# A change to a kernel

A Trainium2 kernel in Tile. Each change is traced through the code before it is run; then its result is given, and at the end why.

## The inputs

From the reference program:

~~~python
D_MODEL = 2048
BATCH = 1
SEQ = 256
DEPTH = 2
GRID_W = 64
CTX_LEN = 256
EPS = 1e-6
CONV_W = 4
CONV_LEFT = 2
LRU_WIDTH = D_MODEL // 2
LRU_BLOCKS = 16
LRU_BLOCK = LRU_WIDTH // LRU_BLOCKS
LRU_C = 8.0
HEAD_DIM = 128
ATT_HEADS = D_MODEL // 256
ATT_KV_HEADS = 2
ATT_GROUP = ATT_HEADS // ATT_KV_HEADS
ATT_WIDTH = ATT_HEADS * HEAD_DIM
KV_WIDTH = ATT_KV_HEADS * HEAD_DIM
WINDOW = 128
ATT_BLOCK = 128
ROPE_THETA = 10000.0
SSD_WIDTH = D_MODEL // 2
SSD_HEAD_DIM = 64
SSD_HEADS = SSD_WIDTH // SSD_HEAD_DIM
SSD_GROUPS = 2
SSD_HPG = SSD_HEADS // SSD_GROUPS
SSD_STATE = 128
SSD_CHUNK = 128
SSD_BC = SSD_GROUPS * SSD_STATE
SSD_CONV_CH = SSD_WIDTH + 2 * SSD_BC
MIX_WIDTH = LRU_WIDTH + ATT_WIDTH + SSD_WIDTH
IN_SIZES = (LRU_WIDTH, LRU_WIDTH, ATT_WIDTH, KV_WIDTH, KV_WIDTH, ATT_WIDTH, SSD_CONV_CH, SSD_WIDTH, SSD_HEADS)
IN_WIDTH = sum(IN_SIZES)
kernel_name = "hybrid_lru_swa_ssd_dit_prefix"
~~~

The reference program's inputs, by name, type and shape:

~~~text
x: float32 [1, 256, 2048]
c: float32 [1, 2048]
ctx: float32 [1, 256, 2048]
c_ctx: float32 [2048]
norm_w: float32 [2, 2048]
ada_w: float32 [2, 2048, 6144]
ada_b: float32 [2, 6144]
w_in: float32 [2, 2048, 7184]
lru_conv_w: float32 [2, 4, 1024]
lru_conv_b: float32 [2, 1024]
lru_ga_w: float32 [2, 2, 16, 64, 64]
lru_ga_b: float32 [2, 2, 1024]
lru_gx_w: float32 [2, 2, 16, 64, 64]
lru_gx_b: float32 [2, 2, 1024]
lru_lambda: float32 [2, 2, 1024]
att_q_norm: float32 [2, 128]
att_k_norm: float32 [2, 128]
att_sink: float32 [2, 8]
ssd_conv_w: float32 [2, 4, 1536]
ssd_conv_b: float32 [2, 1536]
ssd_dt_bias: float32 [2, 2, 16]
ssd_A_log: float32 [2, 2, 16]
ssd_D: float32 [2, 16]
ssd_norm_w: float32 [2, 1024]
w_out: float32 [2, 3072, 2048]
~~~

## The kernel

This version passes the check below. Parts that the changes do not touch are left out, as marked.

~~~python
from contextlib import ExitStack
import numpy as np
import concourse.bass as bass
import concourse.tile as tile
from concourse import mybir
F32 = mybir.dt.float32
F32R = mybir.dt.float32r
AF = mybir.ActivationFunctionType
ALU = mybir.AluOpType
AX = mybir.AxisListType
P = 128
D = 2048
KT = D // P
S = 256
C = 256
T = C + S
DEPTH = 2
EPS = 1e-6
W = 1024
NH = 8
NEG = -1e30
OFF = {"lx": 0, "lg": 1024, "q": 2048, "k": 3072, "v": 3328, "ag": 3584,
       "x": 4608, "B": 5632, "C": 5888, "z": 6144}
DT_OFF = 7168
HEAD = [("B", 0), ("B", 1), ("C", 0), ("C", 1), ("x", 0), ("x", 1), ("x", 2)]
BODY = [("x", i) for i in range(3, 8)]
# ... lines 27 to 32 left out
W_BLOCKS = [(k, ct) for k in range(KT) for ct in HEAD] + [(k, ct) for ct in BODY for k in range(KT)]
NW = len(W_BLOCKS) // 8
CTX_COLS = {"B", "x", "lx", "k", "v"}
OUT_PARTS = (0, 2, 1)
PARAMS = {}
_n = 0
for _name, _w in [("ada_b", 48), ("norm_w", 16), ("lcw", 32), ("lcb", 8), ("gab", 16), ("gxb", 16),
                  ("lam", 16), ("scw", 48), ("scb", 12), ("snw", 8), ("qn", 1), ("kn", 1), ("Drep", 8),
                  ("dtb", 32), ("alog", 32), ("sink", 8)]:
    PARAMS[_name] = (_n, _w)
    _n += _w
NP_ = _n
CONSTS = {}
_n = 0
for _name, _w in [("ident", 128), ("rot", 128), ("trif", 128), ("trir", 128), ("mf", 128), ("mr", 128),
                  ("ones", 128), ("cos", 256), ("sin", 256)]:
    CONSTS[_name] = (_n, _w)
    _n += _w
NC_ = _n
SHARED = {}
for _tag, _bufs, _roles in [
        ("raw", 3, ("raw",)),
        ("ta", 4, ("lt0", "lt1", "prob", "xch", "xcl", "ar1")),
        ("tb", 3, ("ltl", "cv", "qw", "v", "sq")),
        ("tc", 3, ("lh0", "lh1", "ao", "xs", "stage", "ar2")),
        ("td", 4, ("xc", "la2", "lgt", "agt", "cth", "diag", "dts", "xw", "dtraw", "rt1", "awsb")),
        ("te", 1, ("rb", "ptch")),
        ("t4", 3, ("BT", "CT", "Btok", "vh", "vl", "ptlh", "ar0")),
        ("bc", 2, ("bc", "dtw", "kh0", "kh1")),
        ("ee", 2, ("ee", "kl0", "kl1", "ar4")),
        ("H", 3, ("H", "ptll", "ptcl", "ar3")),
        ("bd", 2, ("bdh", "bdl", "qh", "ql")),
        ("sm", 6, ("spe", "sps", "spq", "dtr", "dtz", "dta", "acsT", "asb", "condt", "cond", "ea", "nlam"))]:
    for _r in _roles:
        SHARED[_r] = (_tag, _bufs)
HB = 3
class Kernel:
    def __init__(self, ctx, tc, a, out):
        self.tc, self.nc, self.a, self.out = tc, tc.nc, a, out
        def pool(name, **kw):
            return ctx.enter_context(tc.tile_pool(name=name, bufs=1, **kw))
        self.clock, self.tasks, self.seq = 0.0, [], 0
        self.sb = pool("sb")
        self.ps = pool("ps", space=bass.MemoryType.PSUM)
        self.dr = pool("dr", space=bass.MemoryType.DRAM)
        self.n = 0
    def t(self, shape, role, bufs=1, dt=F32):
        self.n += 1
        tag, bufs = SHARED.get(role, (role, bufs))
        return self.sb.tile(shape, dt, tag=tag, name=f"{role}_{self.n}", bufs=bufs)
    def mx(self):
        self.n += 1
        return self.ps.tile([P, 512], F32, tag="mx", name=f"mx_{self.n}", bufs=4)
    def acc(self):
        self.n += 1
        return self.ps.tile([P, 512], F32, tag="acc", name=f"acc_{self.n}", bufs=3)
    def mm(self, out, lhsT, rhs, start=True, stop=True, pos=None, side=1, transpose=False):
        n = rhs.shape[-1] if len(rhs.shape) == 2 else rhs.shape[1] * rhs.shape[2]
        if transpose:
            self.nc.tensor.transpose(out=out, in_=lhsT, identity=rhs)
            self.clock += 0.11
            return
        kw = {} if pos is None else {"tile_position": pos}
        self.nc.tensor.matmul(out=out, lhsT=lhsT, rhs=rhs, start=start, stop=stop, **kw)
        passes = 1 if rhs.dtype == F32R else 4
        self.clock += passes * max(n / 2400 + 0.0025, 0.0533) / side
    def spawn(self, gen):
        self.seq += 1
        self._step([0.0, self.seq, gen, None])
    def _step(self, task):
        try:
            d = next(task[2])
        except StopIteration:
            return
        if callable(d):
            task[0], task[3] = self.clock, d
        else:
            task[0], task[3] = self.clock + d, None
        self.tasks.append(task)
    def pump(self):
        while True:
            due = [t for t in self.tasks if t[0] <= self.clock and (t[3] is None or t[3]())]
            if not due:
                return
            t = min(due, key=lambda t: (t[0], t[1]))
            self.tasks.remove(t)
            self._step(t)
    def drain(self, until):
        while not until():
            due = [t for t in self.tasks if t[3] is None or t[3]()]
            t = min(due, key=lambda t: (t[0], t[1]))
            self.tasks.remove(t)
            self.clock = max(self.clock, t[0])
            self._step(t)
    def dram(self, shape, name):
        self.n += 1
        return self.dr.tile(shape, F32, tag=f"{name}_{self.n}", name=f"{name}_{self.n}", bufs=1)
    def par(self, name, i, n=1):
        o, w = PARAMS[name]
        assert i + n <= w
        return self.prm[:, o + i:o + i + n]
    def con(self, name):
        o, w = CONSTS[name]
        return self.cst[:, o:o + w]
    def blocks(self, src, n_tiles):
        nc = self.nc
        for i in range(n_tiles):
            raw = self.t([P, 8, P], "raw")
            nc.sync.dma_start(out=raw, in_=src[i].rearrange("p (b c) -> p b c", b=8))
            for h in range(2):
                hi = self.t([P, 4, P], "hi", HB, F32R)
                lo = self.t([P, 4, P], "lo", HB, F32R)
                part = raw[:, 4 * h:4 * h + 4]
                nc.scalar.activation(out=hi, in_=part, func=AF.Copy)
                nc.vector.tensor_tensor(out=lo, in0=part, in1=hi.bitcast(F32), op=ALU.subtract)
                for b in range(4):
                    yield hi[:, b], lo[:, b]
    def mm3(self, acc, block, uh, ul, start, stop):
        hi, lo = block
        self.mm(acc, hi, uh, start, False)
        self.mm(acc, hi, ul, False, False)
        self.mm(acc, lo, uh, False, stop)
    def setup(self):
        nc = self.nc
        self.cst = self.t([P, NC_], "cst", 1)
        nc.sync.dma_start(out=self.cst, in_=self.a["consts"])
        cond = self.t([P, KT, 2], "cond", 1)
        nc.sync.dma_start(out=cond, in_=self.a["cond"].rearrange("p (k c) -> p k c", c=2))
        self.cond = self.t([P, KT, 32], "cond32", 1)
        nc.vector.memset(self.cond, 0.0)
        th = self.t([P, KT, 2], "condt", 1)
        nc.scalar.activation(out=th, in_=cond, func=AF.Tanh, scale=0.5)
        nc.vector.scalar_tensor_tensor(out=th, in0=th, scalar=1.0, in1=cond, op0=ALU.add, op1=ALU.mult)
        nc.vector.tensor_scalar(out=self.cond[:, :, 0:2], in0=th, scalar1=0.5, scalar2=None, op0=ALU.mult)
        self.eps = {}
        for name, v in (("d", EPS), ("w", EPS), ("h", P * EPS), ("s", 2e-35)):
            e = self.t([P, 1], f"eps{name}", 1)
            nc.vector.memset(e, v)
            self.eps[name] = e
    def params(self, l):
        nc = self.nc
        prm = self.t([P, NP_], "prm", 2)
        nc.sync.dma_start(out=prm, in_=self.a["params"][l])
        return prm
    def ada_rows(self, first, xs, us):
        nc = self.nc
        mod, b0 = self.mods[0], PARAMS["ada_b"][0]
        places = ["ar0"] * 3 + ["ar1"] * 4 + ["ar2"] * 3 + ["ar3"] * 3 + ["ar4"] * 2
        rows, n = [], 0
        while len(rows) < 128:
            role = places[n % len(places)]
            w = 2 if role == "ar0" else 1
            rows.append((role, w))
            rows += [None] * (w - 1)
            n += 1
        for q in range(8):
            acc = self.ada_acc()
            for k in range(KT):
                at = rows[16 * q + k]
                if at is not None:
                    role, w = at
                    raw = self.t([P, w, 512], role)
                    src = self.a["ada0"][q, k // 2].rearrange("p (r c) -> p r c", r=2)
                    nc.sync.dma_start(out=raw, in_=src[:, k % 2:k % 2 + w])
                    row = 0
                else:
                    row = 1
                for g in range(4):
                    self.mm(acc[32 * g:32 * g + 32, 0:P], self.cond[:, k], raw[:, row, g * P:(g + 1) * P],
                            k == 0, k == KT - 1, pos=(0, 32 * g), side=3.2)
                if k < KT - 1:
                    yield
            sb = self.t([P, P], "asb")
            nc.vector.tensor_copy(out=sb, in_=acc[:, 0:P])
            tp = self.ada_acc()
            self.mm(tp[:, 0:P], sb, self.con("ident"), transpose=True)
            for g in range(4):
                c = (g % 2) * KT + 2 * q + g // 2
                nc.vector.tensor_scalar(out=mod[:, c], in0=tp[:, 32 * g:32 * g + 2],
                                        scalar1=self.prms[0][:, b0 + c:b0 + c + 1], scalar2=None, op0=ALU.add)
            if q == 0:
                first()
            us += [self.make_u(k, xs, self.rbs, mod) for k in (2 * q, 2 * q + 1)]
            yield
    def ada_acc(self):
        self.n += 1
        return self.ps.tile([P, 512], F32, tag="ada", name=f"ada_{self.n}", bufs=1)
    def ada_wide(self):
        nc = self.nc
        for w in range(4):
            l, part = (0, 2) if w == 0 else (1, w - 1)
            acc = self.ada_acc()
            for k in range(KT):
                for h in range(2):
                    raw = self.t([P, 2, 512], "araw", 1)
                    nc.sync.dma_start(out=raw, in_=self.a["adaw"][w, 2 * k + h].rearrange("p (r c) -> p r c", r=2))
                    yield self.ada_gap
                    for r in range(2):
                        g = 2 * h + r
                        self.mm(acc[32 * g:32 * g + 32], self.cond[:, k], raw[:, r], k == 0, k == KT - 1,
                                pos=(0, 32 * g), side=3.7)
            sb = self.t([P, 512], "awsb")
            nc.scalar.activation(out=sb, in_=acc, func=AF.Copy)
            yield 2.0
            tp = self.ada_acc()
            for b in range(4):
                self.mm(tp[:, b * P:(b + 1) * P], sb[:, b * P:(b + 1) * P], self.con("ident"), transpose=True)
            o = PARAMS["ada_b"][0] + KT * part
            nc.vector.tensor_tensor(
                out=self.mods[l][:, KT * part:KT * part + KT].rearrange("p (g b) c -> p g b c", g=4),
                in0=tp.rearrange("p (b g x) -> p g b x", b=4, g=4)[:, :, :, 0:2],
                in1=self.prms[l][:, o:o + KT].rearrange("p (g b) -> p g b", g=4)[:, :, :, None]
                .to_broadcast([P, 4, 4, 2]), op=ALU.add)
            self.ada_done += 1
    def rstd_rows(self, acc, width, n, eps, wait=2.0):
        nc = self.nc
        nt = width // P
        ss = self.mx()
        for j in range(nt):
            self.mm(ss[:, j:j + 1], acc[:, j * P:(j + 1) * P], self.con("ones")[:, 0:1])
        r = self.t([P, 4], "rs", 3)
        nc.scalar.activation(out=r[:, :nt], in_=ss[:, :nt], func=AF.Sqrt, scale=1.0 / n, bias=eps)
        nc.vector.reciprocal(out=r[:, :nt], in_=r[:, :nt])
        dg = self.t([P, 4, P], "diag")
        nc.vector.tensor_tensor(out=dg[:, :nt], in0=self.con("ident")[:, None, :].to_broadcast([P, nt, P]),
                                in1=r[:, :nt, None].to_broadcast([P, nt, P]), op=ALU.mult)
        yield wait
        rb = self.mx()
        self.mm(rb[:, :width], self.con("ones"), dg[:, :nt])
        self.rb = rb
    def sumsq(self, x, first):
        nc = self.nc
        w = x.shape[-1]
        if first:
            self.ssq = self.t([P, 512], "ssq", 1)
            nc.scalar.activation(out=self.ssq[:, :w], in_=x, func=AF.Square)
        else:
            sq = self.t([P, 512], "sq", 2)
            nc.scalar.activation(out=sq[:, :w], in_=x, func=AF.Square)
            nc.gpsimd.tensor_tensor(out=self.ssq[:, :w], in0=self.ssq[:, :w], in1=sq[:, :w], op=ALU.add)
    def u_tile(self, shape=(P, 512)):
        return self.t(list(shape), "u", 32, F32R)
    def split(self, src, w):
        nc = self.nc
        hi, lo = self.u_tile(), self.u_tile()
        nc.scalar.activation(out=hi[:, :w], in_=src, func=AF.Copy)
        nc.vector.tensor_tensor(out=lo[:, :w], in0=src, in1=hi[:, :w].bitcast(F32), op=ALU.subtract)
        return hi, lo
    def make_u(self, k, xs, rb, mod):
        nc = self.nc
        x = xs[k // 8][:, k % 8]
        g = self.t([P, 2], "gain", 2)
        nc.vector.scalar_tensor_tensor(out=g, in0=mod[:, KT + k], scalar=1.0,
                                       in1=self.par("norm_w", k).to_broadcast([P, 2]), op0=ALU.add, op1=ALU.mult)
        v = self.t([P, 512], "v", 2)
        hi, lo = self.u_tile(), self.u_tile()
        for c, s in ((1, slice(0, C)), (0, slice(C, T))):
            nc.vector.scalar_tensor_tensor(out=v[:, s], in0=rb[:, s], scalar=g[:, c:c + 1], in1=x[:, s],
                                           op0=ALU.mult, op1=ALU.mult)
            sh = mod[:, k, c:c + 1]
            nc.scalar.activation(out=hi[:, s], in_=v[:, s], func=AF.Identity, bias=sh)
            nc.vector.scalar_tensor_tensor(out=lo[:, s], in0=v[:, s], scalar=sh, in1=hi[:, s].bitcast(F32),
                                           op0=ALU.add, op1=ALU.subtract)
        return hi, lo
    def conv(self, dst, px, w, b, segs):
        nc = self.nc
        nc.scalar.activation(out=dst, in_=px, func=AF.Identity, scale=w(2), bias=b)
        d = dst.rearrange("p (s t) -> p s t", s=segs)
        x = px.rearrange("p (s t) -> p s t", s=segs)
        n = d.shape[-1]
        for tap, lo, hi in ((0, 2, n), (1, 1, n), (3, 0, n - 1)):
            sh = tap - 2
            nc.vector.scalar_tensor_tensor(out=d[:, :, lo:hi], in0=x[:, :, lo + sh:hi + sh], scalar=w(tap),
                                           in1=d[:, :, lo:hi], op0=ALU.mult, op1=ALU.add)
    def ssd_begin(self, l):
        nc = self.nc
        self.scw = self.t([P, 60], "scwh", 1)
        o = PARAMS["scw"][0]
        nc.vector.tensor_scalar(out=self.scw, in0=self.prm[:, o:o + 60], scalar1=0.5, scalar2=None, op0=ALU.mult)
        self.BT = self.t([P, 2, 512], "BT", 1)
        self.CT = self.t([P, 2, 512], "CT", 1)
        self.Btok = self.t([P, 4, 256], "Btok", 1)
        self.Xtok = self.t([P, 4, W], "X", 2)
        self.Y = self.t([P, 8, 512], "X", 2)
    def ssd_conv(self, i, px, dst, t0):
        nc = self.nc
        v = self.t([P, 512], "cv", 2)[:, t0:]
        th = self.t([P, 512], "cth", 1)[:, t0:]
        segs = 1 if t0 else 2
        self.conv(v, px, lambda tap: self.scw[:, tap * 12 + i:tap * 12 + i + 1], self.scw[:, 48 + i:49 + i], segs)
        nc.scalar.activation(out=th, in_=v, func=AF.Tanh)
        nc.vector.scalar_tensor_tensor(out=dst, in0=th, scalar=1.0, in1=v, op0=ALU.add, op1=ALU.mult)
    def tok_major(self, src, dst):
        nc = self.nc
        tp = self.mx()
        for c in range(4):
            self.mm(tp[:, c * P:(c + 1) * P], src[:, c * P:(c + 1) * P], self.con("ident"), transpose=True)
        nc.scalar.activation(out=dst, in_=tp.rearrange("p (c t) -> p c t", c=4), func=AF.Copy)
    def ssd_in(self, l, kind, i, px, t0):
        nc = self.nc
# ... lines 333 to 339 left out
        else:
            xs = self.t([P, 512], "xs")
            self.ssd_conv(i, px, xs, 0)
            s = C if l else 0
            nc.gpsimd.tensor_scalar(out=self.Y[:, i, s:], in0=xs[:, s:], scalar1=self.par("Drep", i), scalar2=None,
                                    op0=ALU.mult)
            yield 6.0
            self.tok_major(xs, self.Xtok[:, :, i * P:(i + 1) * P])
        self.ssd_ready += 1
    def dt_weights(self, l):
        nc = self.nc
        raw = self.t([P, KT, 16], "dtraw", 1)
        nc.sync.dma_start(out=raw, in_=self.a["wdt"][l].rearrange("p (k c) -> p k c", c=16))
        wds = []
        for i in range(2):
            wd = self.t([P, 352], "dtw", dt=F32R)
            nc.vector.memset(wd[:, 256:].bitcast(F32), 0.0)
            w2 = wd[:, :256].rearrange("p (k c) -> p k c", c=32)
            part = raw[:, 8 * i:8 * i + 8]
            nc.scalar.activation(out=w2[:, :, 0:16], in_=part, func=AF.Copy)
            nc.vector.tensor_tensor(out=w2[:, :, 16:32], in0=part, in1=w2[:, :, 0:16].bitcast(F32), op=ALU.subtract)
            wds.append(wd)
        return wds
    def ssd_dt(self, l, us, wds):
        nc = self.nc
        acc = self.ada_acc()
        for k in range(KT):
            lhsT = wds[k // 8][:, 32 * (k % 8):32 * (k % 8) + P]
            self.mm(acc, lhsT, us[k][0], k == 0, False)
            self.mm(acc, lhsT, us[k][1], False, k == KT - 1)
            self.pump()
        dts = self.t([32, 512], "dts", 1)
        nc.scalar.activation(out=dts, in_=acc[0:32], func=AF.Copy)
        self.spawn(self.ssd_dt2(dts))
    def ssd_dt2(self, dts):
        nc = self.nc
        yield 2.0
        tp = self.mx()
        for c in range(4):
            self.mm(tp[:, 32 * c:32 * c + 32], dts[:, c * P:(c + 1) * P], self.con("ident")[0:32, 0:32], transpose=True)
        dr = self.t([P, 4, 32], "dtr", 1)
        nc.scalar.activation(out=dr, in_=tp[:, 0:P].rearrange("p (c h) -> p c h", c=4), func=AF.Copy)
        z = self.t([P, 2, 4, 16], "dtz", 1)
        nc.vector.tensor_tensor(out=z[:, 0], in0=dr[:, :, 0:16], in1=dr[:, :, 16:32], op=ALU.add)
        for d in (1, 0):
            b = self.par("dtb", 16 * d, 16)[:, None, :].to_broadcast([P, 4, 16])
            nc.vector.tensor_tensor(out=z[:, d], in0=z[:, 0], in1=b, op=ALU.add)
        zf = z.rearrange("p d c h -> p (d c h)")
        self.dt = self.softplus(zf, P, "dt")
        ea = self.t([P, 32], "ea", 1)
        nc.scalar.activation(out=ea, in_=self.par("alog", 0, 32), func=AF.Exp)
        dta = self.t([P, P], "dta", 1)
        v4 = lambda x: x.rearrange("p (d c h) -> p d c h", d=2, c=4)
        for d in range(2):
            nc.vector.scalar_tensor_tensor(out=v4(dta)[:, d], in0=v4(self.dt)[:, d], scalar=-1.0,
                                           in1=ea[:, None, 16 * d:16 * d + 16].to_broadcast([P, 4, 16]),
                                           op0=ALU.mult, op1=ALU.mult)
        yield 12.0
        pc = self.mx()
        for d, tri in enumerate(("trif", "trir")):
            self.mm(pc[:, 64 * d:64 * d + 64], self.con(tri), dta[:, 64 * d:64 * d + 64])
        self.mm(pc[:, P:2 * P], self.con("ones"), dta)
        pt = self.mx()
        for d, tri in enumerate(("trif", "trir")):
            self.mm(pt[64 * d:64 * d + 64, 0:P], dta[:, 64 * d:64 * d + 64], self.con(tri), pos=(0, 64 * d))
        self.acs = self.t([P, P], "acs", 1)
        nc.vector.tensor_copy(out=self.acs, in_=pc[:, 0:P])
        self.dec = self.t([P, P], "dec", 1)
        nc.scalar.activation(out=self.dec, in_=pc[:, P:2 * P], func=AF.Exp)
        self.wst = self.t([P, P], "wst", 1)
        nc.vector.tensor_tensor(out=self.wst, in0=pc[:, P:2 * P], in1=self.acs, op=ALU.subtract)
        nc.scalar.activation(out=self.wst, in_=self.wst, func=AF.Exp)
# ... lines 412 to 437 left out
    def ssd_core(self, l):
        yield lambda: self.ssd_ready == 13
        ends = []
        for d, order in enumerate(((0, 1, 2, 3), (1, 0, 3, 2))):
            for g in range(2):
                H = [None]
                for n, c in enumerate(order):
                    for step in ("state", "y0", "y1"):
                        if step == "state":
                            if n == 3:
                                continue
                            ends.append(self.ssd_state(d, g, c, H))
                        elif l == 0 or c >= 2:
                            ends.append(self.ssd_y(d, g, c, int(step[1]), H, n == 0))
                        else:
                            continue
                        yield self.core_gap
                        if len(ends) > 1:
                            ends.pop(0)()
                    if n < 3:
                        H = self.H_next
        yield self.core_gap
        ends.pop(0)()
        self.core_done = True
# ... lines 462 to 465 left out
        xw = self.t([P, 8, 64], "xw")
# ... lines 467 to 469 left out
        def end():
            st = self.mx()
            self.mm(st, self.Btok[:, c, g * P:(g + 1) * P], xw.rearrange("p h q -> p (h q)"))
            hn = self.t([P, 512], "H")
            if H[0] is None:
                nc.vector.tensor_copy(out=hn, in_=st)
            else:
                nc.vector.tensor_tensor(out=h3(hn), in0=h3(H[0]),
                                        in1=self.dec[:, col:col + 8, None].to_broadcast([P, 8, 64]), op=ALU.mult)
                nc.vector.tensor_tensor(out=hn, in0=st, in1=hn, op=ALU.add)
            nxt[0] = hn
# ... lines 481 to 491 left out
        cbm = self.cbm
# ... lines 493 to 508 left out
        def end():
            yp = self.mx()
            for j in range(4):
                o = yp[64 * (j % 2):64 * (j % 2) + 64, (j // 2) * P:(j // 2 + 1) * P]
                pos = (0, 64 * (j % 2))
                self.mm(o, xd[:, j], e[:, j], True, first, pos=pos, side=2)
                if not first:
                    hc = (hh * 4 + j) * 64
                    self.mm(o, H[0][:, hc:hc + 64], bc[:, j], False, True, pos=pos, side=2)
            yv = self.Y[:, h0 // 2:h0 // 2 + 2, c * P:(c + 1) * P]
            nc.vector.tensor_tensor(out=yv, in0=yp[:, 0:256].rearrange("p (m t) -> p m t", m=2), in1=yv, op=ALU.add)
# ... lines 520 to 522 left out
        th = self.t([P, 512], "cth")[:, t0:]
# ... lines 524 to 540 left out
    def lru_begin(self, l):
        nc = self.nc
        o = PARAMS["lam"][0]
        ng = self.t([P, 16], "nlam", 1)
        nc.vector.tensor_scalar(out=ng, in0=self.prm[:, o:o + 16], scalar1=-1.0, scalar2=None, op0=ALU.mult)
        sp = self.softplus(ng, 16, "lsp")
        self.s4 = self.t([P, 16], "s4", 1)
        nc.vector.tensor_scalar(out=self.s4, in0=sp, scalar1=-4.0, scalar2=None, op0=ALU.mult)
        self.gb = self.t([P, 32], "gbh", 1)
        o = PARAMS["gab"][0]
        nc.vector.tensor_scalar(out=self.gb, in0=self.prm[:, o:o + 32], scalar1=0.5, scalar2=None, op0=ALU.mult)
        self.bdh, self.bdl = self.t([P, 4, P], "bdh", dt=F32R), self.t([P, 4, P], "bdl", dt=F32R)
        nc.gpsimd.memset(self.bdh.bitcast(F32), 0.0)
        nc.gpsimd.memset(self.bdl.bitcast(F32), 0.0)
        self.lruD = self.dram([8, P, 512], "lruD")
# ... lines 556 to 564 left out
        xc = self.t([P, 512], "xc")
# ... lines 566 to 606 left out
    def lru_g(self, l, m, pg, t0):
        nc = self.nc
        th = self.t([P, 512], "lgt", 1)[:, t0:]
        nc.scalar.activation(out=th, in_=pg, func=AF.Tanh, scale=0.5)
        nc.vector.scalar_tensor_tensor(out=th, in0=th, scalar=1.0, in1=pg, op0=ALU.add, op1=ALU.mult)
        yield lambda: m in self.lru_h
        h = self.lru_h.pop(m)[:, t0:]
        nc.vector.scalar_tensor_tensor(out=h, in0=h, scalar=0.5, in1=th, op0=ALU.mult, op1=ALU.mult)
        nc.sync.dma_start(out=self.lruD[m, :, t0:], in_=h)
        if m == 7:
            self.parts_done.add(0)
    def att_begin(self, l):
        self.kT = {}
        self.vh, self.vl = self.t([P, 4, 256], "vh", dt=F32R), self.t([P, 4, 256], "vl", dt=F32R)
        self.attD = self.dram([8, P, 512], "attD")
    def rope(self, dst, src):
        nc = self.nc
        rp = self.mx()
        self.mm(rp[:, 0:S], self.con("rot"), src)
        t1 = self.t([P, S], "rt1", 1)
        nc.vector.tensor_tensor(out=t1, in0=rp[:, 0:S], in1=self.con("sin"), op=ALU.mult)
        nc.gpsimd.tensor_tensor(out=dst, in0=src, in1=self.con("cos"), op=ALU.mult)
        nc.gpsimd.tensor_tensor(out=dst, in0=dst, in1=t1, op=ALU.add)
# ... lines 630 to 646 left out
    def att_v(self, l, i, pv):
        nc = self.nc
        v = self.t([P, 512], "qw", 2)
        nc.scalar.activation(out=v, in_=pv, func=AF.Copy)
        yield 1.5
        tp = self.mx()
        for c in range(4):
            self.mm(tp[:, c * P:(c + 1) * P], v[:, c * P:(c + 1) * P], self.con("ident"), transpose=True)
        src = tp.rearrange("p (c t) -> p c t", c=4)
        o = slice(i * P, (i + 1) * P)
        nc.scalar.activation(out=self.vh[:, :, o], in_=src, func=AF.Copy)
        nc.vector.tensor_tensor(out=self.vl[:, :, o], in0=src, in1=self.vh[:, :, o].bitcast(F32), op=ALU.subtract)
        self.kv_ready += 1
    def att_q(self, l, h, pq, t0):
# ... lines 661 to 665 left out
        nc.scalar.activation(out=sq[:, t0:], in_=pq, func=AF.Square)
        nc.scalar.activation(out=qw[:, t0:], in_=pq, func=AF.Copy, scale=self.par("qn", 0))
        yield 4.0
        ss = self.mx()
        for j in tiles:
            self.mm(ss[:, j:j + 1], sq[:, j * P:(j + 1) * P], self.con("ones")[:, 0:1])
        j0 = t0 // P
        sc = self.t([P, 4], "qsc", 2)
# ... lines 674 to 676 left out
        qh, ql = self.t([P, 512], "qh", dt=F32R), self.t([P, 512], "ql", dt=F32R)
        nc.scalar.activation(out=qh[:, t0:], in_=qw[:, t0:], func=AF.Copy)
        nc.vector.tensor_tensor(out=ql[:, t0:], in0=qw[:, t0:], in1=qh[:, t0:].bitcast(F32), op=ALU.subtract)
        yield 6.5
        yield lambda: self.kv_ready == 4
        st = {}
        if t0 == 0:
# ... lines 684 to 689 left out
        for j in tiles:
            w = 256 if j < 2 else 512
            js = slice(j * P, (j + 1) * P)
            kh, kl = self.kT[kv]
            self.mm3(st[j], (qh[:, js], ql[:, js]), kh[:, 0:w], kl[:, 0:w], True, True)
            if j >= 2:
                b = slice(384, 512) if j == 2 else slice(256, 384)
                nc.vector.tensor_tensor(out=st[j][:, b], in0=st[j][:, b], in1=self.con("mr" if j == 2 else "mf"),
                                        op=ALU.add)
            nc.vector.tensor_reduce(out=mxv[:, j:j + 1], in_=st[j], axis=AX.X, op=ALU.max)
        ngm = self.t([P, 4], "qng", 2)
        sink = self.par("sink", h)
# ... lines 702 to 717 left out
        if t0 == 0:
            ch, cl = self.t([P, 2, 256], "ptch", dt=F32R), self.t([P, 2, 256], "ptcl", dt=F32R)
        for j in tiles:
            nc.gpsimd.tensor_scalar(out=pr[j], in0=pr[j], scalar1=rs[:, j:j + 1], scalar2=None, op0=ALU.mult)
        yield 8.0
        for j in tiles:
            tp = self.mx()
            n = 2 if j < 2 else 4
            for b in range(n):
                self.mm(tp[:, b * P:(b + 1) * P], pr[j][:, b * P:(b + 1) * P], self.con("ident"), transpose=True)
            src = tp[:, :n * P].rearrange("p (b t) -> p b t", b=n)
            js = slice((j % 2) * P, (j % 2 + 1) * P)
            hi = (ch if j < 2 else lh)[:, :, js]
            nc.scalar.activation(out=hi, in_=src, func=AF.Copy)
            for i, lo in enumerate([cl] if j < 2 else ll):
                nc.vector.tensor_tensor(out=lo[:, :, js], in0=src[:, 2 * i:2 * i + 2],
# ... lines 734 to 746 left out
    def att_g(self, l, h, pg, t0):
        nc = self.nc
        th = self.t([P, 512], "agt", 1)[:, t0:]
        nc.scalar.activation(out=th, in_=pg, func=AF.Tanh, scale=0.5)
        nc.vector.scalar_tensor_tensor(out=th, in0=th, scalar=1.0, in1=pg, op0=ALU.add, op1=ALU.mult)
        yield lambda: h in self.att_o
        o = self.att_o.pop(h)[:, t0:]
        nc.vector.scalar_tensor_tensor(out=o, in0=o, scalar=0.5, in1=th, op0=ALU.mult, op1=ALU.mult)
        nc.sync.dma_start(out=self.attD[h, :, t0:], in_=o)
        if h == NH - 1:
            self.parts_done.add(1)
    def consume(self, l, ct, px, t0):
        kind, i = ct
        self.spawn({"B": lambda: self.ssd_in(l, kind, i, px, t0), "C": lambda: self.ssd_in(l, kind, i, px, t0),
                    "x": lambda: self.ssd_in(l, kind, i, px, t0), "lx": lambda: self.lru_x(l, i, px),
                    "lg": lambda: self.lru_g(l, i, px, t0), "z": lambda: self.ssd_z(l, i, px, t0),
                    "k": lambda: self.att_k(l, i, px), "v": lambda: self.att_v(l, i, px),
                    "q": lambda: self.att_q(l, i, px, t0), "ag": lambda: self.att_g(l, i, px, t0)}[kind]())
    def layer(self, l, xs):
        nc = self.nc
        self.prm, mod = self.prms[l], self.mods[l]
        self.ssd_ready = self.kv_ready = 0
        self.core_done, self.cbm_of = False, None
        self.lru_h, self.att_o, self.parts_done = {}, {}, set()
        t0 = lambda kind: 0 if l == 0 or kind in CTX_COLS else C
        wst = self.blocks(self.a["w_in"][l], NW)
        us = []
        def norm():
            for _ in self.rstd_rows(self.ssq, T, D, self.eps["d"]):
                pass
            self.rbs = self.t([P, 512], "rb")
            nc.scalar.activation(out=self.rbs, in_=self.rb, func=AF.Copy)
        accs = {}
        if l == 0:
# ... lines 781 to 783 left out
        else:
            norm()
            us += [self.make_u(k, xs, self.rbs, mod) for k in range(2)]
        accs = {ct: (self.acc() if i < 3 else self.mx()) for i, ct in enumerate(HEAD)}
        wds = None
        for i, (k, ct) in enumerate((k, ct) for k in range(KT) for ct in HEAD):
            if l == 0:
                for _ in range(2 if i < 8 or i % 6 == 0 else 1):
                    next(rows, None)
            elif i % 7 == 0 and k < KT - 2:
                us.append(self.make_u(k + 2, xs, self.rbs, mod))
            if i == 40:
                wds = self.dt_weights(l)
            s = t0(ct[0])
            self.mm3(accs[ct][:, s:], next(wst), us[k][0][:, s:], us[k][1][:, s:], k == 0, k == KT - 1)
        self.ssd_begin(l)
        for ct in HEAD:
            s = t0(ct[0])
            self.consume(l, ct, accs[ct][:, s:], s)
        self.ssd_dt(l, us, wds)
        self.lru_begin(l)
        self.spawn(self.ssd_core(l))
        if l == 0:
            self.spawn(self.ada_wide())
        for n, ct in enumerate(BODY):
            s = t0(ct[0])
            if ct == ("z", 0):
                self.drain(lambda: self.core_done)
            if ct == ("k", 0):
                self.att_begin(l)
            acc = self.acc()[:, s:]
            for k in range(KT):
                self.mm3(acc, next(wst), us[k][0][:, s:], us[k][1][:, s:], k == 0, k == KT - 1)
                self.pump()
            self.consume(l, ct, acc, s)
        w0 = C if l else 0
        n = T - w0
        xs = [self.t([P, 8, 512], "X", 2) for _ in range(2)]
        for i in range(2):
            src = self.a["xT"] if l == 0 else self.xD
            nc.sync.dma_start(out=xs[i][:, :, w0:], in_=src[:, 8 * i:8 * i + 8, w0:])
        wo = self.blocks(self.a["w_out"][l], 48)
        Y = self.Y
        for pi, part in enumerate(OUT_PARTS):
            self.drain(lambda: part in self.parts_done)
            if l == 0 and pi == 0:
                self.drain(lambda: self.ada_done >= 1)
            mix = []
            for k in range(8):
                if part == 2:
                    src = Y[:, k, w0:]
                else:
                    st = self.t([P, 512], "stage")[:, w0:]
                    nc.sync.dma_start(out=st, in_=(self.lruD if part == 0 else self.attD)[k, :, w0:])
                    src = st
                hi, lo = self.split(src, n)
                mix.append((hi[:, :n], lo[:, :n]))
            for m in range(KT):
                acc = self.acc()[:, w0:]
                for k in range(8):
                    self.mm3(acc, next(wo), mix[k][0], mix[k][1], k == 0, k == 7)
                    self.pump()
                x = xs[m // 8][:, m % 8]
                for c, s in ((1, slice(0, C)), (0, slice(C, T))):
                    if s.start < w0:
                        continue
                    nc.vector.scalar_tensor_tensor(out=x[:, s], in0=acc[:, s.start - w0:s.stop - w0],
                                                   scalar=mod[:, 2 * KT + m, c:c + 1], in1=x[:, s], op0=ALU.mult,
                                                   op1=ALU.add)
                if pi == 2:
                    if l == DEPTH - 1:
                        nc.sync.dma_start(out=self.out[m], in_=x[:, C:])
                    else:
                        self.sumsq(x, m == 0)
                        if m % 8 == 7:
                            nc.sync.dma_start(out=self.xD[:, m - 7:m + 1, C:], in_=xs[m // 8][:, :, C:])
        return xs
    def run(self):
        nc = self.nc
        self.core_gap, self.ada_gap, self.ada_done = 4.0, 5.5, 0
        xs = [self.t([P, 8, 512], "X", 2) for _ in range(2)]
        for i in range(2):
            nc.sync.dma_start(out=xs[i], in_=self.a["xT"][:, 8 * i:8 * i + 8])
        self.setup()
        self.xD = self.dram([P, KT, 512], "xD")
        self.prms = [self.params(l) for l in range(DEPTH)]
        self.mods = [self.t([P, 48, 2], f"mod{l}", 1) for l in range(DEPTH)]
        for k in range(KT):
            self.sumsq(xs[k // 8][:, k % 8], k == 0)
        xs = self.layer(0, xs)
        self.drain(lambda: self.ada_done == 4)
        self.layer(1, xs)
_SHAPES = {"consts": (P, NC_), "cond": (P, KT * 2), "xT": (P, KT, T), "params": (DEPTH, P, NP_),
           "ada0": (8, 8, P, 1024), "adaw": (4, 32, P, 1024), "w_in": (DEPTH, NW, P, 1024), "wdt": (DEPTH, P, KT * 16),
           "gates": (DEPTH, 8, P, 256), "w_out": (DEPTH, 48, P, 1024)}
def _constants():
    i = np.arange(P)
    ident = (i[:, None] == i[None]).astype(np.float32)
    rot = np.zeros((P, P), np.float32)
    rot[np.arange(64) + 64, np.arange(64)] = -1.0
    rot[np.arange(64), np.arange(64) + 64] = 1.0
    trif = (i[:, None] <= i[None]).astype(np.float32)
    trir = (i[:, None] >= i[None]).astype(np.float32)
    mf = np.where(trif > 0, 0.0, NEG).astype(np.float32)
    mr = np.where(trir > 0, 0.0, NEG).astype(np.float32)
    ones = np.ones((P, P), np.float32)
    row = np.repeat(np.arange(S // 64), 64).astype(np.float32)
    col = np.tile(np.arange(64), S // 64).astype(np.float32)
    inv = np.float32(10000.0) ** (-np.arange(32, dtype=np.float32) / np.float32(32))
    ang = np.concatenate([row[:, None] * inv, col[:, None] * inv], axis=-1).T.astype(np.float32)
    cos, sin = np.cos(ang), np.sin(ang)
    return np.ascontiguousarray(np.concatenate(
        [ident, rot, trif, trir, mf, mr, ones, np.concatenate([cos, cos]), np.concatenate([sin, sin])], axis=1),
        dtype=np.float32)
def _layout(a):
    cols = lambda x: x.reshape(-1, P).T
    o = {"consts": _constants()}
    o["cond"] = np.stack([cols(a["c"]), cols(a["c_ctx"])], axis=-1).reshape(P, KT * 2)
    xT = np.concatenate([a["ctx"][0], a["x"][0]], axis=0).T
    o["xT"] = xT.reshape(KT, P, T).transpose(1, 0, 2)
    params, w_in, wdt, gates, w_out = [], [], [], [], []
    for l in range(DEPTH):
        rep = lambda x: np.broadcast_to(x.reshape(1, -1), (P, x.size))
        params.append(np.concatenate([
            cols(a["ada_b"][l]), cols(a["norm_w"][l]), cols(a["lru_conv_w"][l]), cols(a["lru_conv_b"][l]),
            cols(a["lru_ga_b"][l]), cols(a["lru_gx_b"][l]), cols(a["lru_lambda"][l]), cols(a["ssd_conv_w"][l]),
            cols(a["ssd_conv_b"][l]), cols(a["ssd_norm_w"][l]), cols(a["att_q_norm"][l]), cols(a["att_k_norm"][l]),
            cols(np.repeat(a["ssd_D"][l], 64)), rep(a["ssd_dt_bias"][l]), rep(a["ssd_A_log"][l]),
            rep(a["att_sink"][l])], axis=1))
        w = a["w_in"][l].reshape(KT, P, -1)
        blk = np.stack([w[k][:, OFF[n] + i * P:OFF[n] + (i + 1) * P] for k, (n, i) in W_BLOCKS])
        w_in.append(blk.reshape(NW, 8, P, P).transpose(0, 2, 1, 3).reshape(NW, P, 1024))
        wdt.append(w[:, :, DT_OFF:].transpose(1, 0, 2).reshape(P, KT * 16))
        g = np.stack([a["lru_ga_w"][l], a["lru_gx_w"][l]], axis=1)
        g = g.reshape(4, 8, 2, 64, 64).transpose(1, 2, 3, 0, 4)
        gates.append(g.reshape(8, P, 256))
        w = a["w_out"][l].reshape(3, 8, P, KT, P)
        w = w[list(OUT_PARTS)].transpose(0, 3, 2, 1, 4)
        w_out.append(w.reshape(48, P, 1024))
    o["params"], o["w_in"] = np.stack(params), np.stack(w_in)
    w = a["ada_w"][0].reshape(KT, P, 48, P)
    o["ada0"] = np.stack([w[:, :, [2 * q, KT + 2 * q, 2 * q + 1, KT + 2 * q + 1]].reshape(8, 2, P, 512)
                          .transpose(0, 2, 1, 3).reshape(8, P, 1024) for q in range(8)])
    o["adaw"] = np.stack([a["ada_w"][l][:, D * p:D * (p + 1)].reshape(KT, P, 2, 1024).transpose(0, 2, 1, 3)
                          .reshape(32, P, 1024) for l, p in ((0, 2), (1, 0), (1, 1), (1, 2))])
    o["wdt"], o["gates"], o["w_out"] = np.stack(wdt), np.stack(gates), np.stack(w_out)
    return {k: np.ascontiguousarray(v) for k, v in o.items()}
def kernel(**inputs):
    from concourse import bacc
    from concourse.bass_utils import run_bass_kernel_spmd
    arrays = _layout({k: np.asarray(v) for k, v in inputs.items()})
    nc = bacc.Bacc("TRN2", target_bir_lowering=False, num_devices=1)
    aps, given = {}, {}
    for name, shape in _SHAPES.items():
        assert arrays[name].shape == shape, (name, arrays[name].shape)
        given[f"in_{name}_dram"] = arrays[name]
        aps[name] = nc.dram_tensor(f"in_{name}_dram", shape, F32, kind="ExternalInput").ap()
    out = nc.dram_tensor("out_0_dram", (KT, P, S), F32, kind="ExternalOutput").ap()
    with tile.TileContext(nc, schedule_with_timeline_sim=True) as tc, ExitStack() as ctx:
        ctx.enter_context(tc.manual_schedule(engines={mybir.EngineType.PE}))
        Kernel(ctx, tc, aps, out).run()
    r = run_bass_kernel_spmd(nc, [given], core_ids=[0])
    got = r.results[0]["out_0_dram"]
    return np.ascontiguousarray(np.asarray(got).reshape(D, S).T).reshape(1, S, D)
~~~

## The check

Each version is built for the chip and then run in the instruction-level simulator with its race detector on. The run must end, and the outputs must be finite and agree with the reference within bounds. A version can fail by a data race, a semaphore race, a deadlock, NaN or inf, wrong values, a read of memory that it has not written, or a refusal by the build. The simulator fills memory that was never written with NaN and refuses most reads of bytes that still belong to an earlier tile. Tile gives a tile its slot at its first write; tiles of one tag take their slots in the order in which the code first writes them, while other ready work may be reordered; a deadlock over slots is found when the kernel is built.

## Change 1, to the kernel above

~~~diff
--- before.py
+++ after.py
@@ -55,14 +55,14 @@
         ("ta", 4, ("lt0", "lt1", "prob", "xch", "xcl", "ar1")),
         ("tb", 3, ("ltl", "cv", "qw", "v", "sq")),
         ("tc", 3, ("lh0", "lh1", "ao", "xs", "stage", "ar2")),
-        ("td", 4, ("xc", "la2", "lgt", "agt", "cth", "diag", "dts", "xw", "dtraw", "rt1", "awsb")),
-        ("te", 1, ("rb", "ptch")),
+        ("td", 4, ("xc", "la2", "lgt", "agt", "cth", "diag", "dts", "xw", "dtraw", "rt1", "awsb", "cond32")),
+        ("te", 1, ("rb", "ptch", "ssq")),
         ("t4", 3, ("BT", "CT", "Btok", "vh", "vl", "ptlh", "ar0")),
         ("bc", 2, ("bc", "dtw", "kh0", "kh1")),
         ("ee", 2, ("ee", "kl0", "kl1", "ar4")),
         ("H", 3, ("H", "ptll", "ptcl", "ar3")),
         ("bd", 2, ("bdh", "bdl", "qh", "ql")),
-        ("sm", 6, ("spe", "sps", "spq", "dtr", "dtz", "dta", "acsT", "asb", "condt", "cond", "ea", "nlam"))]:
+        ("sm", 6, ("spe", "sps", "spq", "dtr", "dtz", "dta", "acsT", "asb", "condt", "cond", "ea", "nlam", "cbm"))]:
     for _r in _roles:
         SHARED[_r] = (_tag, _bufs)
 HB = 3
@@ -158,12 +158,14 @@
         nc.sync.dma_start(out=self.cst, in_=self.a["consts"])
         cond = self.t([P, KT, 2], "cond", 1)
         nc.sync.dma_start(out=cond, in_=self.a["cond"].rearrange("p (k c) -> p k c", c=2))
-        self.cond = self.t([P, KT, 32], "cond32", 1)
-        nc.vector.memset(self.cond, 0.0)
+        self.cond = self.t([P, KT, 2], "condv", 1)
+        self.cond32 = self.t([P, KT, 32], "cond32", 1)
+        nc.vector.memset(self.cond32, 0.0)
         th = self.t([P, KT, 2], "condt", 1)
         nc.scalar.activation(out=th, in_=cond, func=AF.Tanh, scale=0.5)
         nc.vector.scalar_tensor_tensor(out=th, in0=th, scalar=1.0, in1=cond, op0=ALU.add, op1=ALU.mult)
-        nc.vector.tensor_scalar(out=self.cond[:, :, 0:2], in0=th, scalar1=0.5, scalar2=None, op0=ALU.mult)
+        nc.vector.tensor_scalar(out=self.cond, in0=th, scalar1=0.5, scalar2=None, op0=ALU.mult)
+        nc.vector.tensor_copy(out=self.cond32[:, :, 0:2], in_=self.cond)
         self.eps = {}
         for name, v in (("d", EPS), ("w", EPS), ("h", P * EPS), ("s", 2e-35)):
             e = self.t([P, 1], f"eps{name}", 1)
@@ -198,7 +200,7 @@
                 else:
                     row = 1
                 for g in range(4):
-                    self.mm(acc[32 * g:32 * g + 32, 0:P], self.cond[:, k], raw[:, row, g * P:(g + 1) * P],
+                    self.mm(acc[32 * g:32 * g + 32, 0:P], self.cond32[:, k], raw[:, row, g * P:(g + 1) * P],
                             k == 0, k == KT - 1, pos=(0, 32 * g), side=3.2)
                 if k < KT - 1:
                     yield
@@ -217,32 +219,42 @@
     def ada_acc(self):
         self.n += 1
         return self.ps.tile([P, 512], F32, tag="ada", name=f"ada_{self.n}", bufs=1)
-    def ada_wide(self):
-        nc = self.nc
-        for w in range(4):
+    def ada_wide(self, parts):
+        nc = self.nc
+        yield lambda: self.core_done
+        for w in parts:
             l, part = (0, 2) if w == 0 else (1, w - 1)
-            acc = self.ada_acc()
-            for k in range(KT):
-                for h in range(2):
-                    raw = self.t([P, 2, 512], "araw", 1)
-                    nc.sync.dma_start(out=raw, in_=self.a["adaw"][w, 2 * k + h].rearrange("p (r c) -> p r c", r=2))
+            conds = 1 if w == 3 else 2
+            o = PARAMS["ada_b"][0] + KT * part
+            for cc in range(4):
+                sums = self.t([P, 2, 512], "adas", 1)
+                for k in range(KT):
+                    raw = self.t([P, 512], "araw", 3)
+                    nc.sync.dma_start(out=raw, in_=self.a["adaw"][w, 8 * cc + k // 2, :, k % 2 * 512:k % 2 * 512 + 512])
+                    for c in range(conds):
+                        v = self.cond[:, k, c:c + 1]
+                        if k == 0:
+                            nc.gpsimd.tensor_scalar(out=sums[:, c], in0=raw, scalar1=v, scalar2=None, op0=ALU.mult)
+                        else:
+                            nc.gpsimd.scalar_tensor_tensor(out=sums[:, c], in0=raw, scalar=v, in1=sums[:, c],
+                                                           op0=ALU.mult, op1=ALU.add)
                     yield self.ada_gap
-                    for r in range(2):
-                        g = 2 * h + r
-                        self.mm(acc[32 * g:32 * g + 32], self.cond[:, k], raw[:, r], k == 0, k == KT - 1,
-                                pos=(0, 32 * g), side=3.7)
-            sb = self.t([P, 512], "awsb")
-            nc.scalar.activation(out=sb, in_=acc, func=AF.Copy)
-            yield 2.0
-            tp = self.ada_acc()
-            for b in range(4):
-                self.mm(tp[:, b * P:(b + 1) * P], sb[:, b * P:(b + 1) * P], self.con("ident"), transpose=True)
-            o = PARAMS["ada_b"][0] + KT * part
-            nc.vector.tensor_tensor(
-                out=self.mods[l][:, KT * part:KT * part + KT].rearrange("p (g b) c -> p g b c", g=4),
-                in0=tp.rearrange("p (b g x) -> p g b x", b=4, g=4)[:, :, :, 0:2],
-                in1=self.prms[l][:, o:o + KT].rearrange("p (g b) -> p g b", g=4)[:, :, :, None]
-                .to_broadcast([P, 4, 4, 2]), op=ALU.add)
+                yield self.ada_tail
+                acc = self.ada_acc()
+                for c in range(conds):
+                    self.mm(acc[32 * c:32 * c + 32], self.con("ones")[:, 0:32], sums[:, c], pos=(0, 32 * c), side=2)
+                n = 32 * conds
+                sb = self.t([P, 512], "awsb")
+                nc.scalar.activation(out=sb[:n], in_=acc[:n], func=AF.Copy)
+                yield 2.0
+                tp = self.ada_acc()
+                for b in range(4):
+                    self.mm(tp[:, b * n:b * n + n], sb[:n, b * P:(b + 1) * P], self.con("ident")[:n, :n], transpose=True)
+                m0 = KT * part + 4 * cc
+                nc.vector.tensor_tensor(
+                    out=self.mods[l][:, m0:m0 + 4, 0:conds],
+                    in0=tp[:, 0:4 * n].rearrange("p (b c x) -> p b c x", b=4, c=conds)[:, :, :, 0],
+                    in1=self.prms[l][:, o + 4 * cc:o + 4 * cc + 4][:, :, None].to_broadcast([P, 4, conds]), op=ALU.add)
             self.ada_done += 1
     def rstd_rows(self, acc, width, n, eps, wait=2.0):
         nc = self.nc
@@ -803,8 +815,7 @@
         self.ssd_dt(l, us, wds)
         self.lru_begin(l)
         self.spawn(self.ssd_core(l))
-        if l == 0:
-            self.spawn(self.ada_wide())
+        self.spawn(self.ada_wide((0, 1, 2) if l == 0 else (3,)))
         for n, ct in enumerate(BODY):
             s = t0(ct[0])
             if ct == ("z", 0):
@@ -826,8 +837,8 @@
         Y = self.Y
         for pi, part in enumerate(OUT_PARTS):
             self.drain(lambda: part in self.parts_done)
-            if l == 0 and pi == 0:
-                self.drain(lambda: self.ada_done >= 1)
+            if pi == 0:
+                self.drain(lambda: self.ada_done >= (4 if l else 1))
             mix = []
             for k in range(8):
                 if part == 2:
@@ -860,7 +871,7 @@
         return xs
     def run(self):
         nc = self.nc
-        self.core_gap, self.ada_gap, self.ada_done = 4.0, 5.5, 0
+        self.core_gap, self.ada_gap, self.ada_tail, self.ada_done = 4.0, 2.2, 5.0, 0
         xs = [self.t([P, 8, 512], "X", 2) for _ in range(2)]
         for i in range(2):
             nc.sync.dma_start(out=xs[i], in_=self.a["xT"][:, 8 * i:8 * i + 8])
@@ -871,7 +882,7 @@
         for k in range(KT):
             self.sumsq(xs[k // 8][:, k % 8], k == 0)
         xs = self.layer(0, xs)
-        self.drain(lambda: self.ada_done == 4)
+        self.drain(lambda: self.ada_done == 3)
         self.layer(1, xs)
 _SHAPES = {"consts": (P, NC_), "cond": (P, KT * 2), "xT": (P, KT, T), "params": (DEPTH, P, NP_),
            "ada0": (8, 8, P, 1024), "adaw": (4, 32, P, 1024), "w_in": (DEPTH, NW, P, 1024), "wdt": (DEPTH, P, KT * 16),
@@ -924,7 +935,7 @@
     w = a["ada_w"][0].reshape(KT, P, 48, P)
     o["ada0"] = np.stack([w[:, :, [2 * q, KT + 2 * q, 2 * q + 1, KT + 2 * q + 1]].reshape(8, 2, P, 512)
                           .transpose(0, 2, 1, 3).reshape(8, P, 1024) for q in range(8)])
-    o["adaw"] = np.stack([a["ada_w"][l][:, D * p:D * (p + 1)].reshape(KT, P, 2, 1024).transpose(0, 2, 1, 3)
+    o["adaw"] = np.stack([a["ada_w"][l][:, D * p:D * (p + 1)].reshape(8, 2, P, 4, 512).transpose(3, 0, 2, 1, 4)
                           .reshape(32, P, 1024) for l, p in ((0, 2), (1, 0), (1, 1), (1, 2))])
     o["wdt"], o["gates"], o["w_out"] = np.stack(wdt), np.stack(gates), np.stack(w_out)
     return {k: np.ascontiguousarray(v) for k, v in o.items()}
~~~

### Trace

1. The hunks, in the diff's order.
 - SHARED: `cond32` joins tag `td` (4 slots), `ssq` joins `te` (1 slot), `cbm` joins `sm` (6 slots).
 - `setup`: `self.cond` becomes a [P,16,2] tile `condv`. `self.cond32` is the zero-padded [P,16,32] copy.
 - `ada_rows`: the stationary operand is now `self.cond32[:, k]`.
 - `ada_wide(parts)`: waits for `core_done`. GpSimd sums go into `adas` (1 slot, 4 KiB) from `araw` (now 3 slots of 2 KiB). A ones-matmul, a copy, four transposes and an add follow, through PSUM tag `ada`.
 - `layer`: spawns (0,1,2) in layer 0 and (3,) in layer 1, and the drains test 1 and 4.
 - `run`: new gaps, and the drain tests 3.
 - `_layout`: `adaw` is permuted differently.

2. Tag `te`, one slot. Could two of `ssq`, `rb` and `ptch` be needed at once?
 - `run` writes `ssq` first. `norm` runs `rstd_rows(self.ssq, ...)`, whose matmuls are the last readers, and only then creates `rb`.
 - `rbs` is read by `make_u` for all 16 k, all inside the HEAD loop.
 - `ptch` is made in `att_q` under `if t0 == 0`, in BODY, after those reads.
 - The next printed write of a new `ssq` is at `self.sumsq(x, m == 0)` under `pi == 2`, after `self.drain(lambda: part in self.parts_done)` for part 1, the attention part.
 - Layer 1 begins with `ssq`, then `rb`. There `q` has t0 = 256, so no `ptch` is made.
 - Each lifetime ends before the next first write, and every role is 2 KiB. The sequence is consistent.

3. Tag `td`. `cond32` is 16·32·4 = 2048 B. It lives from `setup` to the last `ada_rows` matmul.
 - In that span the printed lines allocate `diag` (in `norm`) and `dtraw` (i == 40): three live tiles for four slots.
 - Does `ada_rows` finish inside HEAD? It has 8·16 = 128 yields. The loop calls `next` 16 times for i < 8, 104 times for the rest, and 17 more for multiples of 6 from 12 to 108. That is 137 calls, so the generator ends there.
 - Later `cth`, `dts` and `xw` then find that slot released.

4. Tag `sm`. The allocation and full use of `cbm` lie in left-out parts of `ssd_y`. `self.cbm` is visibly read there, and `cbm_of` is reset per layer.
 - `dta` and `asb` are [P,P], so a slot is at least 512 B.
 - `ssd_core` starts only at `ssd_ready == 13`. The printed small tiles of `ssd_dt2` are created before that, and those of `lru_begin` before the core is spawned. Six slots for a rotating `cbm` show no printed cycle.

5. Operands of `setup`.
 - `memset` fills all 32 columns of `cond32`. `tensor_scalar` writes all of `self.cond`, and `tensor_copy` then fills columns 0:2.
 - `ada_rows` therefore reads zeros in columns 2 to 31 as before, and the GpSimd scalars read a fully written `condv`. Tile supplies the DVE→PE and DVE→Pool waits.

6. Does the new `adaw` layout match the load?
 - `reshape(8, 2, P, 4, 512)` has axes k//2, k%2, p, cc, col. `transpose(3, 0, 2, 1, 4)` gives cc, k//2, p, k%2, col, flattened to [32, P, 1024].
 - The load takes `[w, 8 * cc + k // 2, :, k % 2 * 512:k % 2 * 512 + 512]`.
 - cc=0,k=0: block 0, columns 0:512. cc=1,k=5: block 10, columns 512:1024. cc=3,k=15: block 31, columns 512:1024. All land on row 128k+p, column 512cc+j.

7. GpSimd sums.
 - At k=0, `tensor_scalar` writes each `sums[:, c]` in use. k=1 to 15 add in place, element over the same element and within one partition, so the skill's warning about a different core's partitions does not apply.
 - Data, output and scalar are all SBUF fp32. With conds = 1, only c=0 is written and read.
 - Is `scalar_tensor_tensor` legal on this engine? The printed code uses `tensor_scalar` and `tensor_tensor` there. The Trainium skill does not say about this form. No PSUM operand is involved, so its PSUM rule for GpSimd is respected. This stays a residual risk.

8. Ones-matmul.
 - `acc[32 * c:32 * c + 32]` at positions (0,0) and (0,32) gives 32 equal rows per condition, 512 fp32 = one bank.
 - Each starts and stops its own group. The Trainium skill's PSUM page makes the cleared region bank × written quadrant, so c=1 leaves quadrant 0 alone. Both are column tiles of one row position.
 - `sb[:n]` copies rows 0:64 (or 0:32), exactly those written.

9. Transposes and the add.
 - `tp[:, b * n:b * n + n]` receives the [n,128] block b through an n×n identity.
 - The view "p (b c x)" with x=32 picks element b·n+32c. For cc=2, b=3, c=1 that is column 224, and the target is `mods[..., KT*part+11, 1]`, bias `o + 11`. The value belongs to model column 1024+384+p, block 11. It agrees.
 - One PSUM input, one SBUF input, SBUF output.

10. PSUM tag `ada`, one slot.
 - `acc` is last read by the ACT copy before `tp` is written. `tp` is last read by the DVE add before the next `acc`.
 - The other printed users are `ada_rows` and `ssd_dt`. Both precede the spawn in their layer, and `self.drain(lambda: self.ada_done == 3)` ends the layer-0 task before layer 1.

11. Is any modulation read before it is written?
 - Layer 0 gates: `ada_done >= 1`. Layer 1 shift and scale, both conditions: drain at 3. Layer 1 gates: `ada_done >= 4`.
 - Column 1 of the layer-1 gates is never written. It would be read only for slice(0, C), and `if s.start < w0: continue` skips that with w0 = 256.

12. Can slots form a cycle with the fixed PE order?
 - `adas` for cc+1 waits on PE matmuls already earlier in the code. `araw` for k+3 waits on GpSimd step k.
 - `awsb` takes a `td` slot while `lgt` or `agt` may be parked on `yield lambda`. Those held `td` slots beside `awsb` before too, but there are now 16 `awsb` tiles, four of them in layer 1. Waiting for `core_done` removes the overlap with `xw`.
 - Two parked gates plus a `diag` or `rt1` leave one slot. Partly left-out `att_k` and `lru_x` prevent an exact count, and no printed line shows four held.

13. Task loop. A parked `ada_wide` is not due until `core_done`. `drain(core_done)` still has the core's own tasks, and the later `ada_done` drains have `ada_wide` itself due. No empty `min` appears.

14. Space.
 - `araw` goes from 4096 to 6144 B, `adas` adds 4096 and `condv` 128. Separate `ssq` and `cond32` give back 4096, and `cbm` some more. Growth is 2176 B less `cbm`.
 - Visible tags sum to roughly 205 KiB of about 208. Left-out tiles keep the total from being formed, so a refusal is possible but not shown.

15. Weighing.
 - No step found a certain fault. The riskiest new access is the `ssq` written by `self.sumsq(x, m == 0)` in the single `te` slot, closed by the part-1 drain before it.
 - What remains is build risk (space, the GpSimd form), then a `td` slot cycle. The forecast is a pass.

Verdict before the run: it passes the check (chance of passing: 69 in 100).

### Result

The version was refused by the build.

~~~text
ValueError: I-4782: Engine Pool is invalid for TensorScalarPtr instruction. Must be DVE. A scalar_tensor_tensor runs only on the Vector engine (DVE), and the compiler refuses the program. Use nc.vector.scalar_tensor_tensor
  line 828, in layer: self.pump()
  line 119, in pump: self._step(t)
  line 104, in _step: d = next(task[2])
  line 239, in ada_wide: nc.gpsimd.scalar_tensor_tensor(out=sums[:, c], in0=raw, scalar=v, in1=sums[:, c],
~~~

## Trying a fix

The message names line 239, in `ada_wide`: `nc.gpsimd.scalar_tensor_tensor(out=sums[:, c], ...)`. Pool cannot take this instruction; the message says that it must be on DVE. Change 1 brought in the call. Step 7 left exactly this form open as a residual risk. The call is reached at k = 1; k = 0 takes `tensor_scalar` on `nc.gpsimd`, a form that the passing version already uses in `ssd_in`. A repair has to supply the multiply and add in a form that its engine is allowed. `nc.vector` does so with the same operands and no new tile. A Pool product in a temporary tile followed by a Pool add would also be a form in use, but needs more SBUF, which step 14 counts as nearly full. No other printed `nc.gpsimd` call has the refused form.

~~~diff
--- before.py
+++ after.py
@@ -237,5 +237,5 @@
                             nc.gpsimd.tensor_scalar(out=sums[:, c], in0=raw, scalar1=v, scalar2=None, op0=ALU.mult)
                         else:
-                            nc.gpsimd.scalar_tensor_tensor(out=sums[:, c], in0=raw, scalar=v, in1=sums[:, c],
+                            nc.vector.scalar_tensor_tensor(out=sums[:, c], in0=raw, scalar=v, in1=sums[:, c],
                                                            op0=ALU.mult, op1=ALU.add)
                     yield self.ada_gap
~~~

The refused form is now on DVE, where the kernel issues it throughout. All operands are fp32 in SBUF from partition 0, and Tile orders the Pool write at k = 0 before the DVE updates. The sums stay off the PE, and no tile is added. The first refusal may have hidden a space overflow, at about 205 of 208 KiB, or a `td` slot cycle. A pass is more likely than not. Chance of passing: 74 in 100.

The patched version passed the check.

The patched version passes, so the refused call was the fault and no space overflow or `td` cycle stopped the check; it was not run on a chip. The patch cures the fault and adds no order beyond the data. It gives up Pool for k = 1 to 15; only k = 0 stays there. "The sums stay off the PE" holds for those over k: the ones-matmul still sums the partitions on the PE.

## Why change 1 failed

The rule that decides the case is the builder's: it ties `scalar_tensor_tensor` to the Vector engine, whatever the memory and dtype of its operands. Before the change, `ada_wide` summed over k with matmuls, and the printed Pool compute calls elsewhere were `memset`, `tensor_tensor` and `tensor_scalar`. Slots, data and layout play no part in the refusal.

On a chip. The build refuses this version, so no program exists and nothing reaches a chip.

The trace in hindsight. Step 7 asked "Is `scalar_tensor_tensor` legal on this engine?" and closed with "This stays a residual risk". It checked the memory and dtype of the operands and left the pair of engine and instruction unsettled. Step 15 named it as build risk but ranked the `ssq` slot as the riskiest access.

The printed code gave a strong hint. Every other printed `scalar_tensor_tensor` is issued on `nc.vector`, while the other printed GpSimd compute calls are `memset`, `tensor_tensor` and `tensor_scalar`. The Trainium skill's VectorE page also names `scalar_tensor_tensor` among Vector instructions; the refusal itself rests on the builder's rule.

Step 2's "all inside the HEAD loop" is inexact. Layer 1 calls `make_u` for k = 0 and 1 before that loop. Layer 0 needs `us[0]` at i == 0, after only two of the 16 `next` calls that make it, so left-out lines likely advance `ada_rows` first. Such reads come earlier still, so the `te` order stands.

The `td` slot cycle of step 12 was only a suspicion: the patched version still allocates `awsb` in `ada_wide`, and it passes with the same slots.

To carry over. When a change moves arithmetic to GpSimd, check each instruction form against that engine separately: the build accepts no `scalar_tensor_tensor` on Pool, even beside `tensor_scalar` calls on the same SBUF tiles.
